# A change to a kernel

A Trainium2 kernel in raw Bass. Each change is traced through the code before it is run; then its result is given, and at the end why.

## The inputs

From the reference program:

~~~python
D_MODEL = 1024
BATCH = 1
SEQ = 1024
DEPTH = 1
CTX_LEN = 256
GRID_W = 64
D_MIX = D_MODEL
HEAD_DIM = 64
D_ATTN = D_MIX // 2
N_Q_HEADS = D_ATTN // HEAD_DIM
N_KV_HEADS = 2
Q_PER_KV = N_Q_HEADS // N_KV_HEADS
D_KV = N_KV_HEADS * HEAD_DIM
D_LRU = D_MIX - D_ATTN
LRU_BLOCKS = 8
LRU_BLOCK = D_LRU // LRU_BLOCKS
CONV_W = 4
CONV_PAD_LEFT = 2
RG_C = 8.0
ROPE_THETA = 10000.0
ROPE_FREQS = HEAD_DIM // 4
Q_BLOCK = 128
D_IN = D_ATTN + 2 * D_KV + 2 * D_LRU
PEER_HEADS = 8
PEER_NKEYS = 128
PEER_N = PEER_NKEYS * PEER_NKEYS
PEER_DKEY = 256
PEER_TOPK = 16
PEER_CHUNK = 128
N_MOD = 6
EPS = 1e-6
kernel_name = "hybrid_rglru_gqa_peer_prefix_dit"
_drawn_inputs = setup_inputs
def setup_inputs(seed: int = 0) -> dict:
    key = jax.random.key(seed)
    ks = jax.random.split(key, 26)
    f32 = jnp.float32
    def nrm(k, shape, scale):
        return jax.random.normal(k, shape, f32) * scale
    def gain(k, n):
        return 1.0 + 0.02 * jax.random.normal(k, (DEPTH, n), f32)
    a0 = jax.random.uniform(ks[25], (DEPTH, 2, D_LRU), f32, 0.9, 0.999)
    rg_lambda = jnp.log(a0) - jnp.log1p(-a0)
    return {
        "x": nrm(ks[0], (BATCH, SEQ, D_MODEL), 1.0),
        "c": nrm(ks[1], (BATCH, D_MODEL), 1.0),
        "ctx": nrm(ks[2], (BATCH, CTX_LEN, D_MODEL), 1.0),
        "c_ctx": nrm(ks[3], (D_MODEL,), 1.0),
        "w_mod": nrm(ks[4], (DEPTH, D_MODEL, N_MOD * D_MODEL), 0.5 * D_MODEL ** -0.5),
        "b_mod": nrm(ks[5], (DEPTH, N_MOD * D_MODEL), 0.01),
        "g_pre_mix": gain(ks[6], D_MODEL),
        "g_post_mix": gain(ks[7], D_MODEL),
        "g_pre_ffn": gain(ks[8], D_MODEL),
        "g_post_ffn": gain(ks[9], D_MODEL),
        "w_in": nrm(ks[10], (DEPTH, D_MODEL, D_IN), D_MODEL ** -0.5),
        "q_norm_g": gain(ks[11], HEAD_DIM),
        "k_norm_g": gain(ks[12], HEAD_DIM),
        "conv_w": nrm(ks[13], (DEPTH, CONV_W, D_LRU), CONV_W ** -0.5),
        "conv_b": nrm(ks[14], (DEPTH, D_LRU), 0.01),
        "rg_wa": nrm(ks[15], (DEPTH, 2, LRU_BLOCKS, LRU_BLOCK, LRU_BLOCK), LRU_BLOCK ** -0.5),
        "rg_ba": nrm(ks[16], (DEPTH, 2, D_LRU), 0.01),
        "rg_wi": nrm(ks[17], (DEPTH, 2, LRU_BLOCKS, LRU_BLOCK, LRU_BLOCK), LRU_BLOCK ** -0.5),
        "rg_bi": nrm(ks[18], (DEPTH, 2, D_LRU), 0.01),
        "rg_lambda": rg_lambda,
        "w_out": nrm(ks[19], (DEPTH, D_MIX, D_MODEL), D_MIX ** -0.5),
        "peer_wq": nrm(ks[20], (DEPTH, D_MODEL, PEER_HEADS * PEER_DKEY), D_MODEL ** -0.5),
        "peer_subkeys": nrm(ks[21], (DEPTH, PEER_HEADS, 2, PEER_NKEYS, PEER_DKEY // 2), (PEER_DKEY // 2) ** -0.5),
        "peer_u": nrm(ks[22], (DEPTH, PEER_N, D_MODEL), D_MODEL ** -0.5),
        "peer_v": nrm(ks[23], (DEPTH, PEER_N, D_MODEL), D_MODEL ** -0.5),
    }
def setup_inputs(seed=0):
    import zlib
    import numpy as np
    out = dict(_drawn_inputs(seed))
    spreads = {}
    factors = {'g_post_ffn': 8.0, 'q_norm_g': 8.0, 'k_norm_g': 8.0, 'rg_ba': 8.0, 'rg_bi': 6.926}
    for name, (base, spread) in spreads.items():
        noise = np.random.default_rng([zlib.crc32(name.encode()), seed]).standard_normal(out[name].shape)
        drawn = base * np.exp(spread * noise) if base else spread * noise
        out[name] = __import__('jax').numpy.asarray(drawn.astype(out[name].dtype))
    for name, factor in factors.items():
        out[name] = (out[name] * factor).astype(out[name].dtype)
    return out
~~~

## The kernel

This version passes the check below. Parts that the changes do not touch are left out, as marked.

~~~python
from contextlib import ExitStack
import numpy as np
import concourse.bass as bass
from concourse import mybir
ALU = mybir.AluOpType
ACT = mybir.ActivationFunctionType
AX = mybir.AxisListType.X
F32 = mybir.dt.float32
U32 = mybir.dt.uint32
P = 128
D = 1024
KT = D // P
# ... lines 13 to 15 left out
NTOK = NX + NC_
HD = 64
NQ, NKV = 8, 2
D_ATTN = NQ * HD
D_KV = NKV * HD
# ... lines 21 to 29 left out
KEYS = CTX + SEQ
# ... lines 31 to 43 left out
ATT_T = 3 * NQ
# ... lines 45 to 51 left out
OUT_AT, ROWS_AT, HXT_AT, Q_AT = 35, 43, 46, 48
# ... lines 53 to 60 left out
QZ_ROW = 2 * 512 + 2 * HD
# ... lines 62 to 69 left out
    def link(self, ins):
        self.step(ins)
        self.sync()
# ... lines 73 to 75 left out
def layer(nc, t):
    with ExitStack() as ctx:
# ... lines 78 to 81 left out
        ident = sb("ident", [P, P])
# ... lines 83 to 98 left out
        small = sb("small", [P, 64])
# ... lines 100 to 124 left out
        cosr = view(NTOK * HD, NTOK, HD)
        sinr = view(NTOK * HD, NTOK, HD)
        junk = view(D)
        at[0] = max(at[0], lru_at + 5 * LW + 1)
        tabs = view(4 * NTOK * HD, 4, NTOK, HD)
        gq = view(2 * HD, 2, HD)
# ... lines 131 to 169 left out
        pr = view(KEYS)
        pT = view(KEYS, NTOK, P)
        qc = view(4 * P, 4, P)
        lc = view(4 * P, 4, P)
        att = view(4 * P, 4, P)
        at[0] = 0
        wo = view(KT * D, KT, D)
# ... lines 177 to 182 left out
        q_half, z_half = xm_new[:, 0:512], xm_new[:, 512:1024]
        late_q = wo[:, 0:4, :].rearrange("p a b -> p (a b)").rearrange("p (t n) -> p t n", t=KT)
        late_z = wo[:, 4:8, :].rearrange("p a b -> p (a b)").rearrange("p (t n) -> p t n", t=KT)
        mix = pr[:, 0:D]
        sq = pT.rearrange("p t n -> p (t n)")[:, 0:D]
        hxT = view(KT * P, KT, P)
        sel = view(SELS * QP, SELS, QP)
        hot = view(2 * QP)
        wT = view(P)
        idxf = view(P)
        ff = hxT.rearrange("p t n -> p (t n)")
        h_in = [hxT, xm_next.rearrange("p (t n) -> p t n", t=KT)]
# ... lines 195 to 200 stand in the diff
        pairs = cand[:, 0:2 * PAIRS].rearrange("p (h n) -> p h n", h=2)
        pabu = cand[:, 0:P].bitcast(U32).rearrange("p (a h k) -> p a h k", a=2, h=4)
        pab = cand[:, 0:P].rearrange("p (a h k) -> p a h k", a=2, h=4)
        selv = cand[:, P:2 * P].rearrange("p (a h k) -> p a h k", a=2, h=4)
        q_tok = pr[:, 0:D]
        q_T = pT[:, 0:8, :]
        oneh = mix.rearrange("p (h k a) -> p h k a", h=4, k=TOPK)
        ixu = sb("ixu", [P, PH, 2, TOPK], U32)
        posu = sb("posu", [P, PH, TOPK], U32)
        idx_u = sb("idx_u", [P, SLOTS], U32)
        idx_v = [view(P).bitcast(U32) for _ in range(2)]
        assert at[0] <= ATT_AT
        psum = ctx.enter_context(nc.psum_tensor("psum", [P, 8 * 512], F32))
        def bank(b, n=1):
            return psum[:, 512 * b:512 * (b + n)]
        hx_cur = bank(6, 2)
        ffn = bank(4, 2)
        wT_ps = bank(4)[:, 0:P]
        idxT_ps = bank(2)[:, 0:P]
        def kv_bank(m):
            return bank(5 if m % 2 else 4).rearrange("p (t c) -> p t c", t=2)
# ... lines 222 to 228 stand in the diff
            if isinstance(c, int) and c == 0:
                return j
            return SLOTS + LEAD + 3 * RUN * (j // (2 * RUN)) + j % (2 * RUN) - STRIDE
        def v_place(c, j):
            if j < LEAD or isinstance(c, int) and c == NX - 1:
                return SLOTS + j
            if j < SLOTS - TAIL:
                return SLOTS + LEAD + 3 * RUN * ((j - LEAD) // RUN) + 2 * RUN + (j - LEAD) % RUN
            return SLOTS + LEAD + MIXED + j - (SLOTS - TAIL)
        def landed(eng, c, place):
            r = slot(c, place)
            eng.wait_ge(got[r], 16 * ((c * STRIDE + place) // RING + 1))
# ... lines 241 to 246 left out
        S = {n: sem(n) for n in (
            "filled", "passed", "w_qz_loaded", "norm_sq", "norm_var", "norm_sd", "h_stored0", "h_stored1", "raw_q_ready", "raw_z_ready", "raw_q_out", "raw_z_out", "lam_ready", "mod_cols", "vec_chain", "act_chain", "pool_chain", "c_loaded",
            "gains_loaded", "wm_loaded0", "wm_loaded1", "wm_loaded2", "wm_loaded3", "wm_used",
            "acc_loaded", "staged_in0", "staged_in1", "mod_summed", "mod_rows", "mod_out",
            "silu_ready", "tanh_c", "g1_ready", "a2_ready", "b2_ready", "g2_ready",
            "modT_ready", "kvl_loaded", "x_loaded", "x_sq",
            "x_var", "x_sd", "xn_ready", "xT_first", "xT_ready", "hT_vec", "hT_act", "kv_ready", "lru_ready",
            "l_out", "k_sq", "k_var", "k_sd", "krot_ready", "kT_ready",
            "aq_sq", "aq_var", "aq_sd", "aq_rot", "aq_turned", "aq_moved",
            "dstaged0", "dstaged1", "dstaged2", "dmod_used", "tabs_made", "tab_stored",
            "h_in0", "h_in1",
            "q_half_stored", "z_half_stored",
            "hx_moved", "qz_loaded",
            "ff_free", "s_used", "k_staged", "tab_loaded", "lruw_loaded", "bd_loaded",
# ... lines 261 to 268 stand in the diff
            "u_used", "v_used",
            "gelu_in", "gelu_tanh", "w_ready", "wT_ready", "sel_ready", "ffn_sq", "ffn_var",
            "ffn_sd", "ffn_out",  "out_ready", "out_stored")}
        got = [sem(f"got{r}") for r in range(RING)]
        block = ctx.enter_context(nc.Block())
        def wait(eng, name, val):
            if isinstance(val, int) and val <= 0:
                return
            eng.wait_ge(S[name], val)
        @block.sync
        def _(sp):
            for i, name in enumerate(("c", "c_ctx")):
# ... lines 281 to 296 left out
            for i, name in enumerate(("q_norm_g", "k_norm_g")):
                sp.dma_start(gq[:, i, :], t[name].broadcast_to([P, HD])).then_inc(S["tab_loaded"], 16)
# ... lines 299 to 318 left out
            def load_bd():
                sp.wait_ge(S["filled"], 4)
                for d in range(2):
                    for g, w in enumerate(("rg_wa", "rg_wi")):
# ... lines 323 to 338 left out
            for a in range(2):
                sp.dma_start(qz_scr[:, :, D + HD * a:D + HD * a + HD].rearrange("c p d -> p c d"),
# ... lines 341 to 362 left out
            def load_wo(kt, loaded):
                if kt < 4:
                    for kv in range(NKV):
                        o = (kv * NQ // NKV + kt) * HD
                        sp.dma_start(wo[64 * kv:64 * kv + 64, kt, :], t["w_out"][o:o + HD]).then_inc(S[loaded], 16)
                else:
                    sp.dma_start(wo[:, kt, :], t["w_out"][kt * P:kt * P + P]).then_inc(S[loaded], 16)
# ... lines 370 to 386 left out
            def load_l(n):
                sp.wait_ge(S["out_half"], 2 * n)
                sp.dma_start(lc, l_scr[:, :, n * P:n * P + P].rearrange("f p c -> p f c")).then_inc(S["l_loaded"], 16)
# ... lines 390 to 396 left out
            def load_x(n):
                wait(sp, "xm_moved", n)
                sp.dma_start(xm_new, t["xin"][n + NC_])\
                    .then_inc(S["xc_loaded"], 16)
# ... lines 401 to 410 left out
            sp.wait_ge(S["out_half"], 2)
# ... lines 412 to 445 left out
        def _(pool):
            ch = Chain(pool, S["pool_chain"])
            ch.link(nc.gpsimd.memset(ident[:, :], 0.0))
            ch.link(nc.gpsimd.affine_select(out=ident[:, :], in_=ident[:, :], compare_op=ALU.not_equal, fill=1.0,
# ... lines 450 to 544 left out
        def _(act):
# ... lines 546 to 548 left out
            A(csil, ccol, ACT.Tanh, scale=0.5).then_inc(S["tanh_c"], 1)
# ... lines 550 to 555 left out
            def x_mod(m, latent):
# ... lines 557 to 560 left out
                for kt in range(KT):
                    ins = A(tokens(m)[:, kt, P:2 * P], psum[:, D + kt * P:D + (kt + 1) * P], ACT.Identity,
                            scale=modc[:, sc_, kt:kt + 1], bias=modc[:, sh_, kt:kt + 1])
                ins.then_inc(S["hT_act"], 1)
            def k_square(m):
                act.wait_ge(S["kv_ready"], m + 1)
                wait(act, "krot_ready", m)
# ... lines 568 to 571 left out
            def move_l(m):
                for f in range(LF):
                    act.wait_ge(S["lru_ready"], LF * m + f + 1)
                    dst = XL[:, f, m * 256 + PADL + GAP:m * 256 + PADL + GAP + 256] if m else XL[:, f, PADL:PADL + CTX]
                    A(dst, bank(6 + f % 2)[:, 0:256], ACT.Copy).then_inc(S["l_out"], 1)
            def pair(m):
# ... lines 578 to 588 left out
                if m == 1:
                    act.wait_ge(S["aq_turned"], 1)
                    A(qc, bank(4).rearrange("p (j c) -> p j c", j=4), ACT.Copy).then_inc(S["aq_moved"], 1)
                    act.wait_ge(S["raw_z_ready"], 1)
                    A(Z0, bank(6).rearrange("p (f c) -> p f c", f=LF), ACT.Copy).then_inc(S["raw_z_out"], 1)
                    act.wait_ge(S["raw_z_out"], 1)
                    A(zt, Z0, ACT.Square, scale=GELU_C ** 0.5).then_inc(S["z_sq"], 1)
                if m == 2:
                    act.wait_ge(S["z_in"], 1)
                    A(zt, zt, ACT.Tanh, scale=GELU_K).then_inc(S["z_tanh"], 1)
# ... lines 599 to 609 left out
            def gate_r(k):
                d = k % 2
                act.wait_ge(S["gates_r"], k + 1)
                wait(act, "lru_m", k - 1)
                A(tr[d], psum[:, 0:LW], ACT.Tanh, scale=0.5, bias=lrub[:, d, 0, k // 2:k // 2 + 1])\
                    .then_inc(S["r_out"], 1)
            def gate_a(k):
                d = k % 2
                wait(act, "lru_free", k - 1)
                act.wait_ge(S["r_out"], k + 1)
                ch.link(A(av[d], tr[d], ACT.Exp, scale=kcol(k), bias=kcol(k)))
                A(bv[d], av[d], ACT.Square)
                A(tr[d], tr[d], ACT.Tanh, scale=kcol(k), bias=kcol(k)).then_inc(S["lru_a"], 1)
            def gate_i(k):
                d = k % 2
                act.wait_ge(S["gates_i"], k + 1)
                A(ti[d], psum[:, 0:LW], ACT.Tanh, scale=0.5, bias=lrub[:, d, 1, k // 2:k // 2 + 1])\
# ... lines 627 to 633 left out
            A(lt[:, 1, :], lt[:, 0, :], ACT.Exp, scale=-1.0).then_inc(S["lam_exp"], 1)
            for m in range(1, NTOK // 2 - 1):
                pair(m)
            last_pair(NTOK // 2 - 1)
            def lru_clamp(f):
                for d in range(2):
                    act.wait_ge(S["lru_m"], 2 * f + d + 1)
                    ch.step(A(bv[d], bv[d], ACT.Relu, scale=-1.0))
            def lru_roots():
                ch.sync()
                for d in range(2):
                    A(bv[d], bv[d], ACT.Sqrt, scale=0.25).then_inc(S["lru_s"], 1)
            def probs(n, h):
                a, b = 44 + h % 2, 46 + h % 2
                act.wait_ge(S["negmax_ready"], n * NQ + h + 1)
# ... lines 649 to 654 stand in the diff
                    act.wait_ge(S["qz_loaded"], 16 * n)
                else:
                    act.wait_ge(S["raw_q_out"], 1)
                    act.wait_ge(S["raw_z_out"], 2)
                A(q_sq, raw_q, ACT.Square).then_inc(S["aq_sq"], 1)
                A(z_sq, raw_z, ACT.Square, scale=GELU_C ** 0.5).then_inc(S["z_sq"], 1)
            def shape_raw(n):
                act.wait_ge(S["z_in"], n + 1)
                A(z_sq, z_sq, ACT.Tanh, scale=GELU_K).then_inc(S["z_tanh"], 1)
                act.wait_ge(S["aq_var"], n + 1)
                A(small[:, 16:24], small[:, 16:24], ACT.Sqrt).then_inc(S["aq_sd"], 1)
            def move_raw(n):
                act.wait_ge(S["aq_turned"], n + 1)
                A(qc, bank(3).rearrange("p (j c) -> p j c", j=4), ACT.Copy).then_inc(S["aq_moved"], 1)
            def move_late(c):
                act.wait_ge(S["raw_q_ready"], c + 1)
                if c > 1:
                    act.wait_ge(S["xm_moved"], 1)
                if c > 2:
                    act.wait_ge(S["q_half_stored"], 16 * (c - 2))
                A(raw_q if c == 1 else q_half, bank(4), ACT.Copy).then_inc(S["raw_q_out"], 1)
                act.wait_ge(S["raw_z_ready"], c + 1)
                if c > 2:
                    act.wait_ge(S["z_half_stored"], 16 * (c - 2))
                A(qz[:, 512:1024] if c == 1 else z_half, bank(5), ACT.Copy).then_inc(S["raw_z_out"], 1)
            def attention(n, cols, behind):
                probs(n, 0)
                for h in range(NQ):
                    for g in range(3):
                        l, k = 3 * h + g, 4 if g < 2 else 2
# ... lines 685 to 698 stand in the diff
                act.wait_ge(S["out_half"], 2 * n + 2)
                A(sq, psum[:, 0:D], ACT.Square, accum_out=small[:, 48:49]).then_inc(S["norm_sq"], 1)
                if n:
                    A(mix, psum[:, 0:D], ACT.Copy)
                act.wait_ge(S["norm_var"], 2 * n + 1)
                A(small[:, 49:50], small[:, 49:50], ACT.Sqrt).then_inc(S["norm_sd"], 1)
                cols(ROWS_AT)
                act.wait_ge(S["xm_ready"], n + 1)
                A(sq, xm_new, ACT.Square, accum_out=small[:, 48:49]).then_inc(S["norm_sq"], 1)
                act.wait_ge(S["norm_var"], 2 * n + 2)
                A(small[:, 49:50], small[:, 49:50], ACT.Sqrt).then_inc(S["norm_sd"], 1)
                cols(HXT_AT)
# ... lines 711 to 714 left out
                if n == 0:
                    act.wait_ge(S["hxT_ready"], 1)
                    A(hxT[:, 0:4, :], bank(2).rearrange("p (t n) -> p t n", t=4), ACT.Copy)\
                        .then_inc(S["hxT_out"], 1)
                    act.wait_ge(S["hxT_ready"], 2)
                    A(hxT[:, 4:KT, :], bank(3).rearrange("p (t n) -> p t n", t=4), ACT.Copy)\
                        .then_inc(S["hxT_out"], 1)
                else:
                    A(hxT, bank(2, 2).rearrange("p (t n) -> p t n", t=KT), ACT.Copy).then_inc(S["hxT_out"], 1)
                def move_q(i):
                    cols(Q_AT + 3 * i + 3)
                    act.wait_ge(S["q_ready"], 4 * n + i + 1)
                    A(q_tok[:, 512 * (i % 2):512 * (i % 2) + 512], bank(i), ACT.Copy).then_inc(S["q_out"], 1)
                def move_qT(u):
# ... lines 729 to 732 left out
                    A(q_T, bank(2 * u, 2).rearrange("p (t n) -> p t n", t=8), ACT.Copy).then_inc(S["qT_out"], 1)
                if n == 0:
                    for i in range(4):
                        move_q(i)
                        act.wait_ge(S["qT_ready"], i + 1)
                        A(q_T[:, 4 * (i % 2):4 * (i % 2) + 4, :], bank(i).rearrange("p (t n) -> p t n", t=4),
                          ACT.Copy).then_inc(S["qT_out"], 1)
# ... lines 740 to 746 left out
            def move_weights(c):
                act.wait_ge(S["wT_ready"], c + 1)
                ch.link(A(wT, wT_ps, ACT.Copy))
            def columns(c, lo, hi):
                for j in range(lo, hi):
                    i, n = j // QUADS, QP * (j % QUADS) + j // QUADS
                    act.wait_ge(S["v_used"], c * SLOTS + j + 1 - SELS) if j >= SELS else None
                    A(sel[:, j % SELS, :], hot[:, QP - 1 - i:2 * QP - 1 - i], ACT.Copy, scale=wT[:, n:n + 1])\
# ... lines 755 to 758 left out
            def move_sum(c):
                act.wait_ge(S["v_used"], (c + 1) * SLOTS)
                act.wait_ge(S["ff_free"], c + 1)
                A(ff, ffn, ACT.Copy).then_inc(S["ffn_out"], 1)
# ... lines 763 to 769 left out
            def gelu(c):
                act.wait_ge(S["gelu_in"], c + 1)
                A(gx, gx, ACT.Tanh, scale=GELU_K).then_inc(S["gelu_tanh"], 1)
# ... lines 773 to 781 left out
            def lead_columns(c, lo):
                if c + 2 < NX:
                    columns(c, lo, RAW_AT)
                    open_raw(c + 2)
                    columns(c, RAW_AT, SHAPE_AT)
                    shape_raw(c + 2)
                    columns(c, SHAPE_AT, LEAD)
                    move_raw(c + 2)
                else:
                    columns(c, lo, LEAD)
            def none(b):
                pass
            def move_pT(h, g):
# ... lines 795 to 804 stand in the diff
            act.wait_ge(S["kT_ready"], NTOK // 2)
            gate_a(1)
            gate_i(1)
            act.wait_ge(S["mod_out"], 1)
            probs(0, 0)
            for f in range(LF - 1):
                a = 2 * f
                lru_clamp(f)
                if f:
                    move_pv(a - 1)
                lru_roots()
                gate_r(a + 2)
# ... lines 817 to 829 left out
            move_pv(NQ - 3)
            lru_roots()
            for h in (NQ - 2, NQ - 1):
                for g in range(3):
                    move_pT(h, g)
                if h + 1 < NQ:
                    probs(0, h + 1)
                else:
                    act.wait_ge(S["g1_ready"], 1)
                    A(ff, bank(2, 2), ACT.Copy).then_inc(S["g1_moved"], 1)
# ... lines 840 to 878 left out
        def _(dve):
# ... lines 880 to 887 left out
            def x_norm(m):
# ... lines 889 to 893 left out
                ch.link(V.reciprocal(small[:, 4:6], small[:, 2:4]))
# ... lines 895 to 906 left out
            def key_norm(m):
# ... lines 908 to 910 left out
                ch.link(V.tensor_reduce(small[:, 16:20], kswp.rearrange("p (h d) -> p h d", d=HD), AX, ALU.add))
                ch.link(V.tensor_scalar(small[:, 16:20], small[:, 16:20], 1.0 / HD, EPS, ALU.mult, ALU.add))
                dve.sem_inc(S["k_var"], 1)
            def key_rope(m):
                kv = kv_bank(m)
                dve.wait_ge(S["k_sd"], m + 1)
                ch.link(V.reciprocal(small[:, 32:36], small[:, 16:20]))
                for t_ in range(2):
                    ch.step(V.tensor_tensor(
                        kk.rearrange("p (h t d) -> p t h d", h=2, t=2)[:, t_],
                        kv[:, t_, 0:D_KV].rearrange("p (h d) -> p h d", h=2),
                        small[:, 32 + 2 * t_:34 + 2 * t_].unsqueeze(2).broadcast_to([P, 2, HD]), ALU.mult))
                ch.sync()
                wait(dve, "kT_ready", m)
# ... lines 925 to 933 left out
                ch.link(V.tensor_tensor(k3, k3, cos_.unsqueeze(1).broadcast_to([P, 2, 2 * HD]), ALU.mult))
# ... lines 935 to 938 left out
            def query_norm(n, sq, at_):
                dve.wait_ge(S["aq_sq"], n + 1)
                ch.link(V.tensor_reduce(small[:, at_:at_ + NQ], sq.rearrange("p (h d) -> p h d", d=HD), AX, ALU.add))
                ch.link(V.tensor_scalar(small[:, at_:at_ + NQ], small[:, at_:at_ + NQ], 1.0 / HD, EPS,
                                        ALU.mult, ALU.add))
                dve.sem_inc(S["aq_var"], 1)
            def query_rope(n, raw, at_, cos_, sin_, qk_, swp, rot):
                dve.wait_ge(S["aq_sd"], n + 1)
                ch.link(V.reciprocal(small[:, at_ + 16:at_ + 24], small[:, at_:at_ + NQ]))
                heads = "p (h d) -> p h d"
                ch.link(V.tensor_tensor(
                    qk_.rearrange(heads, d=HD), raw.rearrange(heads, d=HD),
                    small[:, at_ + 16:at_ + 24].unsqueeze(2).broadcast_to([P, NQ, HD]), ALU.mult))
                def half_of(ap, which):
                    return ap.rearrange("p (h x s f) -> p h x s f", x=2, s=2, f=16)[:, :, :, which, :]
                for hf_ in range(2):
                    tb = sin_.rearrange("p (x s f) -> p x s f", x=2, s=2)[:, :, hf_, :]
                    ch.step(V.tensor_tensor(half_of(swp, hf_), half_of(qk_, 1 - hf_),
                                            tb.unsqueeze(1).broadcast_to([P, NQ, 2, 16]), ALU.mult))
                ch.sync()
                q3 = qk_.rearrange(heads, d=HD)
                ch.link(V.tensor_tensor(q3, q3, cos_.unsqueeze(1).broadcast_to([P, NQ, HD]), ALU.mult))
# ... lines 961 to 1013 left out
            def shape_raw(n):
# ... lines 1015 to 1018 left out
                dve.wait_ge(S["l_loaded"], 16 * n)
# ... lines 1020 to 1040 left out
            for i in range(2):
                scale, shift = (modc[:, 2 * i + o, :].rearrange("p (g j) -> p g j", g=2) for o in range(2))
                ch.step(V.scalar_tensor_tensor(scale, cols[:, i, 2:4, :], 1.0,
# ... lines 1044 to 1049 left out
            for i in range(2):
                g = gq[:, i, :]
                ch.step(V.tensor_tensor(tabs[:, 2 * i], cosr, g.unsqueeze(1).broadcast_to([P, NTOK, HD]), ALU.mult))
# ... lines 1053 to 1069 left out
            ch.link(V.reciprocal(lt[:, 2, :], lt[:, 2, :]))
# ... lines 1071 to 1105 left out
                y, g = hf(f)[:, lx], Z0[:, f, :]
                if f == LF - 1:
                    ch.link(V.tensor_tensor(lc[:, f, :], y[:, 0:P], hb[:, CTX + GAP:CTX + GAP + P], ALU.add))
                    ch.link(V.scalar_tensor_tensor(lc[:, f, :], lc[:, f, :], 0.5, g, ALU.mult, ALU.mult))
                    dve.sem_inc(S["lc_first"], 1)
                ch.link(V.tensor_tensor(y, y, hb[:, lx], ALU.add))
                if f < LF - 1:
                    ch.link(V.scalar_tensor_tensor(lc[:, f, :], y[:, 0:P], 0.5, g, ALU.mult, ALU.mult))
                    dve.sem_inc(S["lc_first"], 1)
                dve.sem_inc(S["lru_out"], 1)
            def negmax(n, h):
                a = 44 + h % 2
                dve.wait_ge(S["scores_ready"], n * NQ + h + 1)
# ... lines 1119 to 1136 stand in the diff
            def variance(count, at_, sq, var):
                dve.wait_ge(S[sq], count)
                V.tensor_scalar(small[:, at_ + 1:at_ + 2], small[:, at_:at_ + 1], 1.0 / D, EPS,
                                ALU.mult, ALU.add).then_inc(S[var], 1)
            def rstd(count, at_, sd):
                dve.wait_ge(S[sd], count)
                ch.link(V.reciprocal(small[:, at_ + 2:at_ + 3], small[:, at_ + 1:at_ + 2]))
            def top16(lists):
                passed = S["passed"]
                def each(op, alone=True):
                    for vals, idx, src, scratch in lists:
                        ch.step(op(vals, idx, src, scratch))
                    if alone:
# ... lines 1150 to 1156 left out
            def retrieve(n, u, between):
                if n:
                    dve.wait_ge(S["s_ready"], 2 * n + u + 1)
                for j in range(2):
# ... lines 1161 to 1176 left out
                    top16([(top[:, TOPK * (h + i):TOPK * (h + i + 1)], posu[:, h + i, :], pairs[:, i, :],
# ... lines 1178 to 1205 left out
            def route(n, between):
                retrieve(n, 0, between)
                retrieve(n, 1, lambda: None)
                t3 = top.rearrange("p (h k) -> p h k", k=TOPK)
# ... lines 1210 to 1212 left out
            def post_first():
# ... lines 1214 to 1217 left out
                dve.wait_ge(S["xc_loaded"], 16)
# ... lines 1219 to 1231 left out
            def post(n, fill, mix_at, xm_at):
                fill(mix_at)
                variance(2 * n + 1, 48, "norm_sq", "norm_var")
                fill(mix_at + 2)
# ... lines 1236 to 1238 left out
                dve.wait_ge(S["xc_loaded"], 16 * n + 16)
                ch.link(V.tensor_tensor(xm_new, xm_new, mix, ALU.add))
                dve.sem_inc(S["xm_ready"], 1)
                fill(xm_at)
                variance(2 * n + 2, 48, "norm_sq", "norm_var")
                fill(xm_at + 2)
# ... lines 1245 to 1250 left out
            def gates(n):
# ... lines 1252 to 1254 left out
                ch.link(V.reciprocal(small[:, 56:64], small[:, 56:64]))
# ... lines 1256 to 1284 left out
            def filler(c):
                done = [0]
                def fill(upto):
                    hi = min(upto, SLOTS)
                    u_slots(c, done[0], hi)
                    done[0] = max(done[0], hi)
                return fill
            def none(j):
                pass
            negmax(0, 0)
            dve.wait_ge(S["mod_rows"], 1)
            dve.wait_ge(S["gains_loaded"], 48)
            V.scalar_tensor_tensor(rows[:, :], bank(6, 2), one_a2[:, 0:1], rows[:, :], ALU.add, ALU.mult)\
                .then_inc(S["mod_out"], 1)
# ... lines 1299 to 1305 stand in the diff
                    lru_scan(a)
# ... lines 1307 to 1317 stand in the diff
                    negmax(0, a + 2)
                    lru_in(a + 3)
            post_first()
            take_hx()
            copy(xm_cur, xm_new)
            dve.sem_inc(S["xm_moved"], 1)
            route(0, lambda: None)
            open_raw(1)
            fill = filler(0)
            fill(2)
            gates(0)
            shape_raw(1)
            fill(4)
            turn_indices(0)
            attention(1, fill, IN_FIRST)
            post(1, fill, MIX_FIRST, XM_FIRST)
            fill(SLOTS)
# ... lines 1335 to 1342 left out
            for k in range(NX - 2):
                fill = filler(k + 1)
                fill(2)
                gates(k + 1)
                attention(k + 2, fill, IN_LOOP)
                post(k + 2, fill, MIX_AT, XM_AT)
                fill(SLOTS)
# ... lines 1350 to 1369 left out
        def _(pe):
            M = nc.tensor.matmul
            T = nc.tensor.transpose
            pe.wait_ge(S["filled"], 2)
            def x_transpose(m):
                pe.wait_ge(S["xn_ready"], m + 1)
                for tt in range(2):
                    for kt in range(KT):
                        ins = T(psum[:, tt * D + kt * P:tt * D + (kt + 1) * P], xp[:, tt, kt * P:(kt + 1) * P],
                                ident[:, :])
                    ins.then_inc(S["xT_ready" if tt else "xT_first"], 1)
            def gate(k, g):
# ... lines 1382 to 1386 left out
                else:
                    wait(pe, "i_out", k)
                for o in range(0, LW, 512):
                    w = min(512, LW - o)
                    ins = M(psum[:, o:o + w], lhsT=bd[:, (2 * d + g) * LF + f, :], rhs=cu(f)[:, o:o + w],
                            start=True, stop=True)
                ins.then_inc(S["gates_i" if g else "gates_r"], 1)
            def mod_sum():
                pe.wait_ge(S["mod_summed"], 1)
                pe.wait_ge(S["dmod_used"], 4 * DSTAGE)
                for i in range(2):
                    for g, b in ((G1, 0), (B2, 2), (A2, 4), (G2, 6)):
                        ins = M(bank(6 + i)[g:g + QP, :], lhsT=ones[:, 0:QP], rhs=acc[:, b + i, :],
                                start=True, stop=True)
                ins.then_inc(S["mod_rows"], 1)
            def keys(m, tt):
                if tt:
                    pe.wait_ge(S["hT_act"], m + 1)
                else:
                    pe.wait_ge(S["hT_vec"], m + 1)
                    wait(pe, "k_staged", m - 1)
                    if m == 2:
                        pe.wait_ge(S["aq_moved"], 1)
                for kt in range(KT):
                    ins = M(kv_bank(m)[:, tt, :], lhsT=tokens(m)[:, kt, tt * P:tt * P + P],
# ... lines 1412 to 1414 left out
            def first_q():
                pe.wait_ge(S["w_qz_loaded"], 32)
                pe.wait_ge(S["k_staged"], 1)
                for kt in range(KT):
                    ins = M(bank(4), lhsT=tokens(1)[:, kt, 0:P], rhs=w_q[:, kt, :],
                            start=(kt == 0), stop=(kt == KT - 1))
                ins.then_inc(S["raw_q_ready"], 1)
            def turn_q(n, rot, b):
                pe.wait_ge(S["aq_rot"], n + 1)
                for j in range(4):
                    ins = T(bank(b)[:, j * P:(j + 1) * P], rot[:, j * P:(j + 1) * P], ident[:, :])
                ins.then_inc(S["aq_turned"], 1)
            def first_z():
                pe.wait_ge(S["l_out"], 2 * LF - 1)
                for f in range(LF):
                    for kt in range(KT):
                        ins = M(bank(6)[:, f * P:f * P + P], lhsT=w_z[:, kt, f * P:f * P + P],
                                rhs=tokens(1)[:, kt, 0:P], start=(kt == 0), stop=(kt == KT - 1))
                ins.then_inc(S["raw_z_ready"], 1)
            def recurrent(m, f):
                pe.wait_ge(S["hT_vec"], m + 1)
                pe.wait_ge(S["hT_act"], m + 1)
                wait(pe, "l_out", LF * m + f - 1)
# ... lines 1438 to 1440 left out
                for kt in range(KT):
                    ins = M(bank(6 + f % 2)[:, 0:256], lhsT=w_kvl[:, kt, o:o + P], rhs=tokens(m)[:, kt, :],
                            start=(kt == 0), stop=(kt == KT - 1))
                ins.then_inc(S["lru_ready"], 1)
            def turn_keys(m):
                pe.wait_ge(S["krot_ready"], m + 1)
                for tt in range(2):
                    ins = T(kv_bank(m)[:, 0, tt * P:tt * P + P], krot[:, tt * P:tt * P + P], ident[:, :])
# ... lines 1449 to 1474 left out
            for g in range(4):
                M(bank(4)[QP * g:QP * g + QP, :], lhsT=ones[0:1, 0:QP], rhs=bmod[0:1, 512 * g:512 * g + 512],
                  start=True, stop=False)
            for kt in range(KT):
# ... lines 1479 to 1482 left out
                for g in range(4):
                    ins = M(bank(4)[QP * g:QP * g + QP, :], lhsT=sil32[:, kt, :],
                            rhs=wm(kt)[:, 512 * g:512 * g + 512], start=False, stop=(kt == KT - 1))
            ins.then_inc(S["wm_used"], 1)
            pe.wait_ge(S["mod_cols"], 1)
            for j in range(4):
                ins = T(bank(6)[:, j * P:(j + 1) * P], rowm[:, j * P:(j + 1) * P], ident[:, :])
            ins.then_inc(S["modT_ready"], 1)
            pe.wait_ge(S["kvl_loaded"], 16)
            pe.wait_ge(S["mod_cols"], 2)
            for m in range(NTOK // 2 - 1):
                pair(m)
            last_pair(NTOK // 2 - 1)
# ... lines 1496 to 1515 stand in the diff
                if kt == 0:
                    pe.wait_ge(S["i_out"], 2 * LF)
                    pe.wait_ge(S["wo_first"], 16 * 7)
# ... lines 1519 to 1525 stand in the diff
                    ins = M(bank(i), lhsT=att[:, kt, :] if kt < 4 else lc[:, kt - 4, :],
                            rhs=wo[:, kt, 512 * i:512 * i + 512], start=(kt == 0), stop=(kt == 3))
                    if kt == 3:
                        ins.then_inc(S["out_half"], 1)
            def scores(n, h):
                if h == 0:
                    pe.wait_ge(S["aq_moved"], n + 1)
                    wait(pe, "idxT_copied", n)
                wait(pe, "probs_ready", n * NQ + h)
                o, at_ = 64 * (h % 2), score_at(n)
                for b in range(0, KEYS, 512):
                    w = min(512, KEYS - b)
                    ins = M(psum[:, at_ + b:at_ + b + w], lhsT=qc[o:o + 64, h // 2, :], rhs=kT[o:o + 64, b:b + w],
                            start=True, stop=True)
                ins.then_inc(S["scores_ready"], 1)
            def attention(n, fill, behind):
                scores(n, 0)
                for h in range(NQ):
# ... lines 1544 to 1551 stand in the diff
                        wait(pe, "pt_out", n * ATT_T + l)
                        for j in range(4 if g < 2 else 2):
# ... lines 1554 to 1567 stand in the diff
            def late_raw(c):
                b = c % 2
                if c == 1:
                    pe.wait_ge(S["w_qz_loaded"], 64)
                pe.wait_ge(S["h_in%d" % b], 16 * ((c + 1) // 2))
                wait(pe, "raw_q_out", c - 1)
                for kt in range(KT):
                    ins = M(bank(4), lhsT=h_in[b][:, kt, :], rhs=late_q[:, kt, :], start=(kt == 0), stop=(kt == KT - 1))
                ins.then_inc(S["raw_q_ready"], 1)
                pe.wait_ge(S["raw_z_out"], c)
                for f in range(LF):
                    for kt in range(KT):
                        ins = M(bank(5)[:, f * P:f * P + P], lhsT=late_z[:, kt, f * P:f * P + P], rhs=h_in[b][:, kt, :],
                                start=(kt == 0), stop=(kt == KT - 1))
                ins.then_inc(S["raw_z_ready"], 1)
            def spread(b, r, ready):
                for i in range(2):
                    ins = M(bank(b + i), lhsT=ident[r:r + 1, r:r + 1].broadcast_to([1, P]),
                            rhs=rows[r:r + 1, 512 * i:512 * i + 512], start=True, stop=True)
# ... lines 1587 to 1608 stand in the diff
                    spread(2, G1, "g1_ready")
                    fill(ROWS_AT)
                    pe.wait_ge(S["xm_ready"], n + 1)
                    spread(2, A2, "a2_ready")
                    spread(0, B2, "b2_ready")
                else:
                    spread(4, A2, "a2_ready")
                    spread(6, B2, "b2_ready")
                fill(HXT_AT)
                for kt in range(KT):
                    if n == 0 and kt == 0:
                        pe.wait_ge(S["hx_ready"], 1)
                    elif kt == 0 or n == 0 and kt == 4:
# ... lines 1622 to 1624 left out
                    ins = T(psum[:, 1024 + kt * P:1024 + (kt + 1) * P], hx_new[:, kt * P:(kt + 1) * P], ident[:, :])
                ins.then_inc(S["hxT_ready"], 1)
                fill(Q_AT)
# ... lines 1628 to 1632 left out
                def q(i):
                    for kt in range(KT):
                        fill(Q_AT + 3 * i + kt // 3)
                        if n == 0 and i == 0 and kt == 4:
                            pe.wait_ge(S["hxT_out"], 2)
                        ins = M(bank(i), lhsT=hxT[:, kt, :], rhs=wq[:, kt, 512 * i:512 * i + 512],
                                start=(kt == 0), stop=(kt == KT - 1))
                    ins.then_inc(S["q_ready"], 1)
                def turn_keyed(u):
                    fill(QT_AT[u])
                    pe.wait_ge(S["q_out"], 4 * n + 2 * u + 2)
                    for j in range(8):
                        ins = T(bank(2 * u + j // 4)[:, (j % 4) * P:(j % 4 + 1) * P], q_tok[:, j * P:(j + 1) * P],
                                ident[:, :])
                    ins.then_inc(S["qT_ready"], 1)
                def compare(u):
                    fill(S_AT[u])
                    pe.wait_ge(S["qT_out"], 2 * n + u + 3)
                    for j in range(8):
                        ins = M(similar(u, j), lhsT=q_T[:, j, :], rhs=skT[:, 8 * u + j, :], start=True, stop=True)
                    ins.then_inc(S["s_ready"], 1)
                def turn_first(i):
                    pe.wait_ge(S["q_out"], i + 1)
                    for j in range(4):
                        ins = T(bank(i)[:, j * P:(j + 1) * P], q_tok[:, (4 * (i % 2) + j) * P:(4 * (i % 2) + j + 1) * P],
                                ident[:, :])
                    ins.then_inc(S["qT_ready"], 1)
                def compare_first(i):
                    pe.wait_ge(S["qT_out"], i + 1)
                    for j in range(4):
                        ins = M(bank(i)[:, j * NK:(j + 1) * NK], lhsT=q_T[:, 4 * (i % 2) + j, :],
# ... lines 1664 to 1680 left out
            def turn_weights(c):
                wait(pe, "ffn_out", c)
                pe.wait_ge(S["w_ready"], c + 1)
                T(wT_ps, wt, ident[:, :]).then_inc(S["wT_ready"], 1)
            def turn_indices(n):
                pe.wait_ge(S["idx_ready"], 2 * n + 2)
                T(idxT_ps, idxf, ident[:, :]).then_inc(S["idxT_ready"], 1)
            def v_slots(c, lo, hi):
                for j in range(lo, hi):
# ... lines 1690 to 1692 left out
                    for b in range(2):
                        ins = M(bank(4 + b)[QP * q:QP * q + QP, :], lhsT=sel[:, j % SELS, :],
# ... lines 1695 to 1705 left out
            for s in range(2 * LF):
                if s == NQ - 2:
                    out_first(0)
# ... lines 1709 to 1712 left out
                if s == NQ - 2:
                    out_first(4)
                    out_first(5)
# ... lines 1716 to 1718 left out
                if s == NQ - 1:
                    pe.wait_ge(S["probs_ready"], NQ)
                    spread(2, G1, "g1_ready")
                    out_first(6)
                values(s)
                if s == NQ - 2:
                    out_first(1)
# ... lines 1726 to 1747 left out
            for k in range(NX - 2):
                done = [LEAD]
                def fill(b):
                    hi = min(LEAD + b // RUN * RUN, SLOTS)
                    v_slots(k, done[0], hi)
                    done[0] = max(done[0], hi)
                attention(k + 2, fill, none)
                post(k + 2, fill)
                fill(SLOTS)
# ... lines 1757 to 1771 left out
def _rope_tables():
    f = np.float32
    nf = HD // 4
# ... lines 1775 to 1778 left out
    cos = np.stack([cos, cos], 2).reshape(SEQ, HD)
    sin = np.stack([-sin, sin], 2).reshape(SEQ, HD)
    cos = np.concatenate([np.ones((CTX, HD), f), cos])
    sin = np.concatenate([np.zeros((CTX, HD), f), sin])
    return [np.ascontiguousarray(a.reshape(NTOK, P, HD).transpose(1, 0, 2).astype(f)) for a in (cos, sin)]
# ... lines 1784 to 1812 left out
~~~

## The check

Each version is built for the chip and then run in the instruction-level simulator with its race detector on. The run must end, and the outputs must be finite and agree with the reference within bounds. A version can fail by a data race, a semaphore race, a deadlock, NaN or inf, wrong values, a read of memory that it has not written, or a refusal by the build. The simulator fills memory that was never written with NaN and refuses most reads of bytes that still belong to an earlier tile.

## Change 1, to the kernel above

~~~diff
--- before.py
+++ after.py
@@ -195,6 +195,7 @@
         q_sq, q_rot = pr[:, 0:512], pr[:, 512:1024]
         z_sq = pT[:, 0:LF, :]
         act_, gx, wt, gate, top = (view(SLOTS) for _ in range(5))
+        tok = top
         cand = pT[:, 8:10, :].rearrange("p t n -> p (t n)")
         cnd2 = att
         tv = pr[:, D:D + 4 * TOPK].rearrange("p (i a k) -> p i a k", i=2, a=2)
@@ -222,7 +223,11 @@
         def score_at(n):
             return 512 * 3 if isinstance(n, int) and n == 0 else 0
         def first_pv(h):
-            return bank(6 + h % 2)[0:64, 2 * P:3 * P]
+            return bank(6 + h % 2)[:, 2 * P:2 * P + HD]
+        def pair_at(n, i):
+            if n == 0:
+                return bank(7 if i == 3 else 6)[:, 3 * P:4 * P]
+            return bank(3)[:, 2 * P:3 * P]
         def similar(u, i):
             return bank(2 * u + i // 4)[:, (i % 4) * NK:(i % 4 + 1) * NK]
         def u_place(c, j):
@@ -261,8 +266,8 @@
             "conv_done", "gates_r", "gates_i", "r_out", "i_out", "lru_a", "lru_m", "lru_i", "lru_s",
             "lru_free", "lru_out", "lc_first", "lru_stored0", "lru_stored1", "z_sq", "z_tanh", "z_in", "z_done", "lam_exp",
             "wq_loaded", "wo_first", "wo_loaded", "g1_moved",
-            "l_loaded", "xc_loaded", "scores_ready", "negmax_ready", "probs_ready", "probs_normed",
-            "pt_ready", "pt_out", "pv_ready", "att_ready", "out_half",
+            "l_loaded", "xc_loaded", "scores_ready", "negmax_ready", "probs_ready", "sum_inverted",
+            "pt_ready", "pt_out", "pv_ready", "tok_ready", "pair_turned", "att_ready", "out_half",
             "xm_ready", "hx_ready", "hxT_ready", "hxT_out", "q_ready",
             "q_out", "qT_ready", "qT_out", "s_first", "s_ready",  "gate_in", "gate_exp",
             "idx_ready", "xm_moved", "idxT_ready", "idxT_copied", "hot_made",
@@ -649,6 +654,13 @@
                 wait(act, "pt_ready", n * ATT_T + 3 * h)
                 A(pr, psum[:, score_at(n):score_at(n) + KEYS], ACT.Exp, scale=HD ** -0.5, bias=small[:, a:a + 1],
                   accum_out=small[:, b:b + 1]).then_inc(S["probs_ready"], 1)
+            def move_tok(n, h, pv):
+                o, b = HD * (h % 2), 46 + h % 2
+                act.wait_ge(S["sum_inverted"], n * NQ + h + 1)
+                A(tok[:, o:o + HD], pv, ACT.Copy, scale=small[:, b:b + 1]).then_inc(S["tok_ready"], 1)
+            def move_pair(n, i):
+                act.wait_ge(S["pair_turned"], 4 * n + i + 1)
+                A(att[:, i, :], pair_at(n, i), ACT.Copy).then_inc(S["att_ready"], 1)
             def open_raw(n):
                 act.wait_ge(S["idx_ready"], 2 * n)
                 if n > 1:
@@ -685,14 +697,17 @@
                         cols(HEAD_EVERY * h + FIRST_T + g)
                         act.wait_ge(S["pt_ready"], n * ATT_T + l + 1)
                         A(pT[:, 4 * g:4 * g + k, :], bank(3)[:, 0:k * P], ACT.Copy).then_inc(S["pt_out"], 1)
+                    if h % 2 == 0 and h:
+                        move_pair(n, h // 2 - 1)
                     if h + 1 < NQ:
                         probs(n, h + 1)
                     cols(HEAD_EVERY * h + FIRST_T + 3)
                     act.wait_ge(S["pv_ready"], n * NQ + h + 1)
-                    o = 64 * (h % 2)
-                    A(att[o:o + 64, h // 2, :], bank(3)[0:64, 0:P], ACT.Copy).then_inc(S["att_ready"], 1)
+                    move_tok(n, h, bank(3)[:, 0:HD])
                     behind(h)
             def post(n, cols):
+                if n:
+                    move_pair(n, 3)
                 cols(OUT_AT + 6)
                 if n == 0:
                     A(small[:, 43:44], one_a2[:, 0:1], ACT.Sqrt)
@@ -795,10 +810,13 @@
                 l, k = 3 * h + g, 4 if g < 2 else 2
                 act.wait_ge(S["pt_ready"], l + 1)
                 A(pT[:, 4 * g:4 * g + k, :], bank(6 + l % 2)[:, 0:k * P], ACT.Copy).then_inc(S["pt_out"], 1)
+                if g == 2 and h % 2 == 0 and h:
+                    move_pair(0, h // 2 - 1)
             def move_pv(h):
-                o = 64 * (h % 2)
                 act.wait_ge(S["pv_ready"], h + 1)
-                A(att[o:o + 64, h // 2, :], first_pv(h), ACT.Copy).then_inc(S["att_ready"], 1)
+                move_tok(0, h, first_pv(h))
+                if h == NQ - 1:
+                    move_pair(0, 3)
             act.wait_ge(S["krot_ready"], NTOK // 2)
             act.wait_ge(S["tab_stored"], 32)
             gate_r(1)
@@ -1119,18 +1137,17 @@
                 ch.link(V.tensor_reduce(small[:, a:a + 1], psum[:, score_at(n):score_at(n) + KEYS], AX, ALU.max))
                 V.tensor_scalar(small[:, a:a + 1], small[:, a:a + 1], -HD ** -0.5, None, ALU.mult)\
                     .then_inc(S["negmax_ready"], 1)
-            def normalise(n, h):
+            def invert_sum(n, h):
                 b = 46 + h % 2
                 dve.wait_ge(S["probs_ready"], n * NQ + h + 1)
-                ch.link(V.reciprocal(small[:, b:b + 1], small[:, b:b + 1]))
-                V.tensor_scalar(pr, pr, small[:, b:b + 1], None, ALU.mult).then_inc(S["probs_normed"], 1)
+                V.reciprocal(small[:, b:b + 1], small[:, b:b + 1]).then_inc(S["sum_inverted"], 1)
             def attention(n, fill, at):
                 first_max, first_norm, next_max, every = at
                 fill(first_max)
                 negmax(n, 0)
                 for h in range(NQ):
                     fill(first_norm + every * h)
-                    normalise(n, h)
+                    invert_sum(n, h)
                     if h + 1 < NQ:
                         fill(next_max + every * h)
                         negmax(n, h + 1)
@@ -1299,7 +1316,7 @@
             lru_in(1)
             for f in range(LF):
                 a = 2 * f
-                normalise(0, a)
+                invert_sum(0, a)
                 if f + 2 < LF:
                     conv(f + 2)
                 if f + 1 < LF:
@@ -1307,11 +1324,11 @@
                     negmax(0, a + 1)
                     lru_scan(a + 1)
                     lru_in(a + 2)
-                    normalise(0, a + 1)
+                    invert_sum(0, a + 1)
                 else:
                     negmax(0, a + 1)
                     lru_scan(a)
-                    normalise(0, a + 1)
+                    invert_sum(0, a + 1)
                     lru_scan(a + 1)
                 join(f)
                 if f + 1 < LF:
@@ -1496,20 +1513,26 @@
             def turn_probs(h, g):
                 l = 3 * h + g
                 if g == 0:
-                    pe.wait_ge(S["probs_normed"], h + 1)
+                    pe.wait_ge(S["probs_ready"], h + 1)
                     if h == 0:
                         pe.wait_ge(S["mod_out"], 1)
                 else:
-                    wait(pe, "att_ready", h)
+                    wait(pe, "tok_ready", h)
+                    wait(pe, "att_ready", (h - 1) // 2)
                 wait(pe, "pt_out", l - 1)
                 for j in range(4 if g < 2 else 2):
                     kt = 4 * g + j
                     ins = T(bank(6 + l % 2)[:, j * P:(j + 1) * P], pr[:, kt * P:(kt + 1) * P], ident[:, :])
                 ins.then_inc(S["pt_ready"], 1)
+                if g == 2 and h % 2 == 0 and h:
+                    turn_pair(0, h // 2 - 1)
+            def turn_pair(n, i):
+                pe.wait_ge(S["tok_ready"], n * NQ + 2 * i + 2)
+                T(pair_at(n, i), tok, ident[:, :]).then_inc(S["pair_turned"], 1)
             def values(h):
                 pe.wait_ge(S["pt_out"], 3 * h + 3)
                 for kt in range(NTOK):
-                    ins = M(first_pv(h), lhsT=v[:, kt, 64 * (h % 2):64 * (h % 2) + 64], rhs=pT[:, kt, :],
+                    ins = M(first_pv(h), lhsT=pT[:, kt, :], rhs=v[:, kt, 64 * (h % 2):64 * (h % 2) + 64],
                             start=(kt == 0), stop=(kt == NTOK - 1))
                 ins.then_inc(S["pv_ready"], 1)
             def out_first(kt):
@@ -1519,7 +1542,7 @@
                 elif kt in (2, 3, 7):
                     pe.wait_ge(S["wo_loaded"], 16 * 5)
                 if kt < 4:
-                    pe.wait_ge(S["att_ready"], 2 * kt + 2)
+                    pe.wait_ge(S["att_ready"], kt + 1)
                 else:
                     pe.wait_ge(S["lc_first"], kt - 3)
                 for i in range(2):
@@ -1544,8 +1567,10 @@
                     fill(HEAD_EVERY * h + FIRST_T)
                     if h + 1 < NQ:
                         scores(n, h + 1)
-                    pe.wait_ge(S["probs_normed"], n * NQ + h + 1)
-                    pe.wait_ge(S["att_ready"], n * NQ + h)
+                    pe.wait_ge(S["probs_ready"], n * NQ + h + 1)
+                    pe.wait_ge(S["tok_ready"], n * NQ + h)
+                    if h:
+                        wait(pe, "att_ready", 4 * n + (h - 1) // 2)
                     for g in range(3):
                         fill(HEAD_EVERY * h + FIRST_T + g)
                         l = 3 * h + g
@@ -1554,14 +1579,16 @@
                             kt = 4 * g + j
                             ins = T(bank(3)[:, j * P:(j + 1) * P], pr[:, kt * P:(kt + 1) * P], ident[:, :])
                         ins.then_inc(S["pt_ready"], 1)
+                    if h % 2 == 0 and h:
+                        turn_pair(n, h // 2 - 1)
                     fill(HEAD_EVERY * h + FIRST_T + 3)
-                    pv = bank(3)[0:64, 0:P]
+                    pv = bank(3)[:, 0:HD]
                     for kt in range(NTOK):
                         if kt == 8:
                             pe.wait_ge(S["pt_out"], n * ATT_T + 3 * h + kt // 4 + 1)
                         elif kt == 0:
                             pe.wait_ge(S["pt_out"], n * ATT_T + 3 * h + 3)
-                        ins = M(pv, lhsT=v[:, kt, 64 * (h % 2):64 * (h % 2) + 64], rhs=pT[:, kt, :],
+                        ins = M(pv, lhsT=pT[:, kt, :], rhs=v[:, kt, 64 * (h % 2):64 * (h % 2) + 64],
                                 start=(kt == 0), stop=(kt == NTOK - 1))
                     ins.then_inc(S["pv_ready"], 1)
                     behind(h)
@@ -1587,22 +1614,27 @@
                 ins.then_inc(S[ready], 1)
             def post(n, fill):
                 fill(OUT_AT)
-                pe.wait_ge(S["att_ready"], n * NQ + NQ)
                 if n:
+                    turn_pair(n, 3)
+                    pe.wait_ge(S["att_ready"], 4 * n + 3)
                     pe.wait_ge(S["wo_loaded"], 16 * 17)
                 else:
                     pe.wait_ge(S["wo_loaded"], 16 * 5)
                 def out(i, kt):
                     return M(bank(i), lhsT=att[:, kt, :] if kt < 4 else lc[:, kt - 4, :],
-                             rhs=wo[:, kt, 512 * i:512 * i + 512], start=(kt == 0), stop=(kt == KT - 1))
+                             rhs=wo[:, kt, 512 * i:512 * i + 512], start=(kt == 0), stop=(kt == 3))
                 if n == 0:
-                    for kt in (2, 7, 3):
-                        out_first(kt)
+                    out_first(2)
+                    turn_pair(0, 3)
+                    out_first(7)
+                    out_first(3)
                 else:
                     pe.wait_ge(S["z_done"], n)
                     for i in range(2):
-                        for kt in range(KT):
-                            fill(OUT_AT + 3 * i + kt // 3)
+                        for j, kt in enumerate((0, 1, 2, 4, 5, 6, 7, 3)):
+                            fill(OUT_AT + 3 * i + j // 3)
+                            if kt == 3:
+                                pe.wait_ge(S["att_ready"], 4 * n + 4)
                             ins = out(i, kt)
                         ins.then_inc(S["out_half"], 1)
                 if n:
~~~

### Trace

1. Hunks in order.
- `tok = top`: new alias of a `view(SLOTS)` buffer, used as [128,128].
- `first_pv(h)` becomes bank 6+h%2, 128 partitions, columns 256:320. New `pair_at`: for n=0 bank 6 (bank 7 for i=3) columns 384:512, otherwise bank 3 columns 256:384.
- Semaphores: `probs_normed` goes; `sum_inverted`, `tok_ready`, `pair_turned` come.
- ScalarE `move_tok` (PSUM to `tok`, scale `small[:, b]`) and `move_pair` (PSUM to `att[:, i]`); `att_ready` now counts 4 per n.
- ScalarE `attention`, `post`, `move_pT`, `move_pv` call them.
- VectorE `normalise` becomes `invert_sum`: reciprocal only.
- TensorE `turn_probs` waits, new `turn_pair`, swapped operands in `values` and `attention`, `out_first` wait, `post` reordered with kt=3 last.

2. Operands and values. `lhsT=pT[:, kt, :]` is [128 keys,128 tokens] and `rhs` is [128 keys,64], so the output is [128,64], matching `HD` columns. The per-token sum is a [128,1] scale on token partitions. Transposing `tok` puts head 2i on partitions 0:64 and head 2i+1 on 64:128, the old `att` layout. The unnormalised `pr` is at most 1 because of the `negmax` bias. `out(i, kt)` runs 0,1,2,4,5,6,7,3 with `start` on kt=0, issued first. `turn_pair(0, 3)` between `out_first(2)` and `out_first(7)` writes bank 7, so the groups open in banks 0 and 1 keep their bits.

3. Is `small[:, 46+h%2]` overwritten before `move_tok(h)` reads it? The next writer is `probs(h+2)`. In `attention` ScalarE runs `probs(h+1)` (other column), `move_tok(h)`, and a trip later `probs(h+2)`. That instruction waits `pt_ready >= n*24+3(h+2)`, raised by TensorE after `tok_ready >= n*NQ+h+1`. The same chain orders VectorE's reciprocal, since `move_tok` waits `sum_inverted`. For n=0, `probs(0,h+2)` needs all three groups of `turn_probs(h+1)`, and g=1 waits `tok_ready >= h+1`. Closed by those waits.

4. Removed wait `probs_normed`. It ordered the transposes of `pr` after VectorE's normalising write; `invert_sum` no longer writes `pr`, and `probs_ready` covers ScalarE's write. `negmax(h+2)` overwriting `small[:, 44+h%2]` still follows `invert_sum(h+1)`, which waits `probs_ready >= h+2`. It also held TensorE behind VectorE progress. For n≥1 h=0, `scores` → `negmax` → `probs` still passes through VectorE.

5. Bank 3, n=1 (`ATT_T` = 24).
- h=0: transposes wait `tok_ready >= 8`, groups wait `pt_out >= 24+l`; pv at columns 0:64 waits `pt_out >= 27`; `move_tok` waits `pv_ready >= 9`.
- h=1: waits `tok_ready >= 9` and `att_ready >= 4`.
- h=2: after g=2, TensorE runs `turn_pair(1,0)` with the single wait `tok_ready >= 10`, already met at the top of h=2. ScalarE at that time runs the g=2 copy `bank(3)[:, 0:256]`, released by `pt_ready >= 33`. The transpose writes columns 256:384, all partitions. The old contents of 256:384 (group g=1) were read before `pt_out >= 32`, which g=2 waited on. No byte overlaps, but nothing orders the g=2 copy against this transpose in the same bank.
- ScalarE then runs `move_pair(1,0)` after `pair_turned >= 5`, reading 256:384. TensorE meanwhile waits `pt_out >= 33` and issues ten pv matmuls into columns 0:64 of bank 3. No wait for `att_ready >= 5` precedes them; it comes only at h=3.
- The Trainium skill, "PSUM — Partial Sum Buffer", states that two engines on one bank and quadrant at once collide even at disjoint columns, and that guarding must be by bank. Both pairs are such unordered accesses, repeated at h=4 and h=6 and for every n≥1.

6. Last pair, n≥1. `turn_pair(n,3)` waits `tok_ready >= 8n+8`, so bank 3 is quiet. `move_pair(n,3)` raises `att_ready` to 4n+4, awaited at kt=3, before `spread(2, G1)` writes banks 2 and 3. Ordered by that wait.

7. Banks 6 and 7, n=0. Group l uses bank 6+l%2.
- h=2: l=6,7,8 give banks 6,7,6. `turn_pair(0,0)` follows l=8 and writes bank 6 columns 384:512, waiting only `tok_ready >= 2`, already met at g=1. ScalarE's `move_pT(2,2)` reads bank 6 columns 0:256 once `pt_ready >= 9`. Group l=6, the earlier owner of 384:512, was read before `pt_out >= 7`. Bytes are disjoint; the bank access is unordered.
- `values(2)` waits `pt_out >= 9` and writes bank 6 columns 256:320, while `move_pair(0,0)`, next on ScalarE, reads 384:512 of bank 6. No wait links them.
- h=3: l=9 goes to bank 7; l=10 to bank 6 waits `tok_ready >= 3` and `att_ready >= 1`, which protects both the pv and the pair bytes.
- h=7: pv in bank 7 at 256:320; `turn_pair(0,3)` waits `tok_ready >= 8`; clean.
- This is the earliest instance of the collision in step 5.

8. Is `tok` overwritten before `turn_pair` reads it? `move_tok(2)` waits `pv_ready >= 3` (n=0), raised by matmuls after `turn_pair(0,0)`. The Trainium skill, "TensorE: Matmul & The Clock Gate", states that matmuls complete in program order and a transpose is a matmul. Closed. Both halves of `tok` are written before the first read, through `tok_ready >= 2i+2`.

9. Alias with `top`. VectorE runs `route(0)`, `gates(0)`, then `attention(1)`; `move_tok(1,0)` waits `sum_inverted >= 9`, raised after `gates(0)`, with chain links between. `retrieve(n)` writes `top` after `s_ready` (for n=0 first after `s_first`), downstream of `turn_pair(n,3)`. Other readers of `top`, and the overlap of this view with early buffers during n=0, are in lines left out.

10. Counts and deadlock. Per n: 8 `tok_ready`, 4 `pair_turned`, 4 `att_ready`, one incrementing engine each. n=0: `out_first(1)` at s=6 needs `att_ready >= 2`, given at h=4; `out_first(2)` needs 3, from `move_pT(6,2)`; `out_first(3)` needs 4, after `turn_pair(0,3)`, which needs `move_pv(7)`. At h=0 the wait value `(0-1)//2` = -1 is skipped by `wait`. `move_pv(a-1)` sits before the next head's g=1 copy in the printed parts; the rest of that order is left out. `cnd2 = att` is reached by `move_pair` only behind the `invert_sum` chain of step 9. No cycle appears in the printed lines.

11. Weighing. Shapes, counts and byte-level orderings close. Two unordered same-bank pairs remain for each even head from 2: `turn_pair` against the g=2 copy, and the pv matmuls against `move_pair`. The missing order is certain from the printed waits, first at n=0, h=2 in bank 6. The Trainium skill does not say how finely the race detector tracks PSUM; if by bytes only, the version would pass. The forecast is a data race by PSUM bank conflict.

Verdict before the run: it fails with a data race (chance of passing: 30 in 100).

### Result

The version failed with a data race.

~~~text
PsumBankConflict: PSUM bank conflict (core 0): Activation READ(psum) and the earlier PE WRITE(psum) both use PSUM bank 6, partitions 0-31, and nothing orders them: the earlier instruction is PE instruction #512 and engine Activation is only synchronized with PE instructions through #511.
Prior Instruction I-18737 :  PE Matmult wait:S[tok_ready]>=2 out=[dt.float32@psum_set+3456:[[4096, 128], [1, 128]]] in=[dt.float32@ident_set:[[128, 128], [1, 128]], dt.float32@arena_set+25792:[[30272, 128], [1, 128]]] start_tensor_calc=True stop_tensor_calc=True is_transpose=True tile_size=(128, 128) tile_position=(0, 0)  update:S[pair_turned]++1
Current Instruction I-8994 : ACT Activation wait:S[pt_ready]>=9 out=[dt.float32@arena_set+28480:[[30272, 128], [1, 256]]] in=[dt.float32@psum_set+3072:[[4096, 128], [1, 256]], 0, 1, 0] func=ActivationFunctionType.Copy  update:S[pt_out]++1
~~~

## Trying a fix

Step 7 found this: PE #512, `turn_pair(0, 0)` in bank 6, is unordered against `move_pT(2, 2)`. Turning the pair before group 2's transposes puts it behind `pt_ready`; an `att_ready` wait must precede the pv matmuls. Step 5's bank 3 gets both cures.

~~~diff
--- before.py
+++ after.py
@@ -1521,10 +1521,10 @@
                     wait(pe, "att_ready", (h - 1) // 2)
                 wait(pe, "pt_out", l - 1)
+                if g == 2 and h % 2 == 0 and h:
+                    turn_pair(0, h // 2 - 1)
                 for j in range(4 if g < 2 else 2):
                     kt = 4 * g + j
                     ins = T(bank(6 + l % 2)[:, j * P:(j + 1) * P], pr[:, kt * P:(kt + 1) * P], ident[:, :])
                 ins.then_inc(S["pt_ready"], 1)
-                if g == 2 and h % 2 == 0 and h:
-                    turn_pair(0, h // 2 - 1)
             def turn_pair(n, i):
                 pe.wait_ge(S["tok_ready"], n * NQ + 2 * i + 2)
@@ -1532,4 +1532,6 @@
             def values(h):
                 pe.wait_ge(S["pt_out"], 3 * h + 3)
+                if h % 2 == 0 and h:
+                    pe.wait_ge(S["att_ready"], h // 2)
                 for kt in range(NTOK):
                     ins = M(first_pv(h), lhsT=pT[:, kt, :], rhs=v[:, kt, 64 * (h % 2):64 * (h % 2) + 64],
@@ -1576,10 +1578,10 @@
                         l = 3 * h + g
                         wait(pe, "pt_out", n * ATT_T + l)
+                        if g == 2 and h % 2 == 0 and h:
+                            turn_pair(n, h // 2 - 1)
                         for j in range(4 if g < 2 else 2):
                             kt = 4 * g + j
                             ins = T(bank(3)[:, j * P:(j + 1) * P], pr[:, kt * P:(kt + 1) * P], ident[:, :])
                         ins.then_inc(S["pt_ready"], 1)
-                    if h % 2 == 0 and h:
-                        turn_pair(n, h // 2 - 1)
                     fill(HEAD_EVERY * h + FIRST_T + 3)
                     pv = bank(3)[:, 0:HD]
@@ -1589,4 +1591,6 @@
                         elif kt == 0:
                             pe.wait_ge(S["pt_out"], n * ATT_T + 3 * h + 3)
+                            if h % 2 == 0 and h:
+                                pe.wait_ge(S["att_ready"], 4 * n + h // 2)
                         ins = M(pv, lhsT=pT[:, kt, :], rhs=v[:, kt, 64 * (h % 2):64 * (h % 2) + 64],
                                 start=(kt == 0), stop=(kt == NTOK - 1))
~~~

Group 2's `pt_out` wait frees the bank before the pair is turned, and `pt_ready` releases ScalarE after it. `move_pair` directly follows the copy that the pv matmuls already await, so the new `att_ready` wait adds no cycle, and counts stay. The remaining risk is a fault behind this one, above all `tok` sharing the bytes of `top`, whose other users and earlier neighbours are partly left out. A pass is more likely than not. Chance of passing: 72 in 100.

The patched version passed the check.

The failing message and the passing run bear out the cause for `turn_pair` against the group 2 copy. No message named the other pair, the pv matmuls against `move_pair`; that it was unordered follows from the printed waits. The patch orders both pairs. Its two cures, and its bank 6 and bank 3 edits, were not tested apart, and the patched version was not run on a chip. The patch cures the fault. For even heads from 2, it gives up the overlap of the pv matmuls with `move_pair`, which one bank does not allow. The `top` alias raised no message.

## Why change 1 failed

The deciding rule comes from the Trainium skill, "PSUM — Partial Sum Buffer": two engines must not use one bank and quadrant at once, whatever the columns. That page reports error status 1004 and wrong data for such collisions, so a run on a chip could end with that status and wrong values when the two overlap in time.

Before the change, the next write to the copy's bank was `values(2)`, which waited for `pt_out >= 9`.

The trace in hindsight. Step 7 decided it, with the unordered transpose and copy at n=0, h=2; its finding holds. The result settles the doubt of step 11: the detector reports a conflict by bank and partitions although the bytes are disjoint. The second fault, pv matmuls against `move_pair` (steps 5 and 7), was not reported in the failing run. The patched version closes it with `att_ready` waits before those matmuls. Steps 9 and 10 rested partly on left-out lines; the patched version passed the check with `tok = top` unchanged.

To carry over. When a change adds a TensorE write into spare columns of a PSUM bank that another engine reads in the same quadrant, check that the reader waits, directly or through a chain of other engines' waits and increments (as `probs` does through `negmax`), for a semaphore increment on the last TensorE write issued to that bank and quadrant before the read, or on a later TensorE matmul, transpose or drain. Check too that the next TensorE write there waits for that read to end; disjoint columns do not separate the accesses.
